# A change to a kernel

A Trainium2 kernel in raw Bass. Each change is traced through the code before it is run; then its result is given, and at the end why.

## The inputs

From the reference program:

~~~python
D_MODEL = 1024
BATCH = 1
SEQ = 256
DEPTH = 4
DEC_BATCH = 8
DEC_SEQ = 1
PAST_LEN = 256
PAGE_SIZE = 128
N_MIXERS = 3
N_RET_LAYERS = (DEPTH + 2) // 3
N_POOL_LAYERS = (DEPTH + 1) // 3
N_ATT_LAYERS = DEPTH // 3
RET_HEADS = 4
RET_DK = D_MODEL // RET_HEADS
RET_DV = 2 * D_MODEL // RET_HEADS
RET_CHUNK = 128
RET_IN = 2 * RET_HEADS * RET_DK + 2 * RET_HEADS * RET_DV
POOL_WINDOWS = (2, 4, 8, 16)
POOL_GROUPS = len(POOL_WINDOWS)
POOL_GW = D_MODEL // POOL_GROUPS
POOL_PREV = max(POOL_WINDOWS) - 1
ATT_GROUPS = ((128, 1), (512, 4), (2048, 16))
ATT_HEADS = 16
ATT_DH = D_MODEL // ATT_HEADS
ATT_IN = len(ATT_GROUPS) * 3 * ATT_HEADS * ATT_DH
FFN_HIDDEN = ((8 * D_MODEL + 3 * 256 - 1) // (3 * 256)) * 256
NORM_EPS = 1e-6
GN_EPS = 1e-5
NEG_INF = -1e30
kernel_name = 'hybrid_retention_pool_dilated_decoder_step'
_drawn_inputs = setup_inputs
def setup_inputs(seed: int = 0) -> dict:
    key = jax.random.key(seed)
    ks = jax.random.split(key, 16)
    d = D_MODEL
    def nrm(k, shape, scale=1.0):
        return jax.random.normal(k, shape, jnp.float32) * scale
    wb = [min(w, PAST_LEN) for (w, _) in ATT_GROUPS]
    return {
        'x_prompt': nrm(ks[0], (BATCH, SEQ, d)),
        'x_sample': nrm(ks[1], (DEC_BATCH, DEC_SEQ, d)),
        'state_ret': nrm(ks[2], (N_RET_LAYERS, DEC_BATCH, RET_HEADS, RET_DK, RET_DV)),
        'state_pool': nrm(ks[3], (N_POOL_LAYERS, DEC_BATCH, POOL_PREV, d)),
        'cache_kv_g0': nrm(ks[4], (N_ATT_LAYERS, DEC_BATCH, wb[0], 2, ATT_HEADS, ATT_DH)),
        'cache_kv_g1': nrm(ks[5], (N_ATT_LAYERS, DEC_BATCH, wb[1], 2, ATT_HEADS, ATT_DH)),
        'cache_kv_g2': nrm(ks[6], (N_ATT_LAYERS, DEC_BATCH, wb[2], 2, ATT_HEADS, ATT_DH)),
        'norm_gains': 1.0 + nrm(ks[7], (DEPTH, 4, d), 0.05),
        'w_in_ret': nrm(ks[8], (N_RET_LAYERS, d, RET_IN), d ** -0.5),
        'w_out_ret': nrm(ks[9], (N_RET_LAYERS, RET_HEADS * RET_DV, d), (RET_HEADS * RET_DV) ** -0.5),
        'w_grp_pool': nrm(ks[10], (N_POOL_LAYERS, POOL_GROUPS, POOL_GW, POOL_GW), POOL_GW ** -0.5),
        'scale_pool': 1.0 + nrm(ks[11], (N_POOL_LAYERS, d), 0.1),
        'w_in_attn': nrm(ks[12], (N_ATT_LAYERS, d, ATT_IN), d ** -0.5),
        'w_out_attn': nrm(ks[13], (N_ATT_LAYERS, d, d), d ** -0.5),
        'w_ffn_in': nrm(ks[14], (DEPTH, d, 2 * FFN_HIDDEN), d ** -0.5),
        'w_ffn_out': nrm(ks[15], (DEPTH, FFN_HIDDEN, d), FFN_HIDDEN ** -0.5),
    }
def setup_inputs(seed=0):
    import zlib
    import numpy as np
    out = dict(_drawn_inputs(seed))
    spreads = {}
    factors = {}
    for name, (base, spread) in spreads.items():
        noise = np.random.default_rng([zlib.crc32(name.encode()), seed]).standard_normal(out[name].shape)
        drawn = base * np.exp(spread * noise) if base else spread * noise
        out[name] = __import__('jax').numpy.asarray(drawn.astype(out[name].dtype))
    for name, factor in factors.items():
        out[name] = (out[name] * factor).astype(out[name].dtype)
    return out
~~~

## The kernel

This version passes the check below. Parts that the changes do not touch are left out, as marked.

~~~python
from contextlib import ExitStack
import numpy as np
import concourse.bass as bass
from concourse import mybir
F32 = mybir.dt.float32
F32R = mybir.dt.float32r
ALU = mybir.AluOpType
ACT = mybir.ActivationFunctionType
AX = mybir.AxisListType
P = 128
D = 1024
SEQ = 256
DECB = 8
T = SEQ + DECB
# ... lines 15 to 18 left out
RH, RDK, RDV = 4, 256, 512
# ... lines 20 to 24 left out
GAMMA = [1.0 - 2.0 ** (-5 - h) for h in range(RH)]
UC = 256
# ... lines 27 to 32 stand in the diff
    n = len(GROUPS) * AH
    return (2.0 ** (-8.0 * np.arange(1, n + 1) / n)).reshape(len(GROUPS), AH)
# ... lines 35 to 82 left out
def trunk(nc, io):
    (x_prompt, x_sample, state_ret, state_pool, cache0, cache1, cache2, gains_d, w_in_ret, w_out_ret,
     w_grp, scale_pool, w_in_attn, w_out_attn, w_ffn_in, w_ffn_out, t_base, t_ret, t_pool, t_att,
     y_prompt, y_sample, ret_p, ret_s, pool_p, pool_s, kv0_p, kv0_s, kv1_p, kv1_s, kv2_p, kv2_s) = io
# ... lines 87 to 90 left out
    where = {}
    for sub in range(N_SUB):
# ... lines 93 to 126 left out
    NU = len(units)
    size = [int(np.prod(u.shape[1:])) for u in units]
    on_pool = []
    for sub in range(N_SUB):
        end = where[sub + 1, "in"] if sub + 1 < N_SUB else NU
        whole = sub % 2 == 0 and sub // 2 % 3 == 0
        after = sub % 2 == 1 and sub // 2 % 3 == 0
# ... lines 134 to 138 left out
    for sub in range(N_SUB):
# ... lines 140 to 149 left out
    POOL_SUB, ATT_SUB = 2, 4
    def out_end(sub):
# ... lines 152 to 157 stand in the diff
    with ctx:
        def sb(name, shape, dt=F32, stack=ctx):
            return stack.enter_context(nc.sbuf_tensor(name, shape, dt))
        def sem(name):
            return ctx.enter_context(nc.semaphore(name))
        acc = ctx.enter_context(nc.psum_tensor("acc", [P, 4, 512], F32))
        mix = ctx.enter_context(nc.psum_tensor("mix", [P, 4, 512], F32))
# ... lines 165 to 174 left out
        std = sb("std", [P, T])
        rstd_post = sb("rstd_post", [P, T])
        rstd_pre = sb("rstd_pre", [P, T])
        warm = sb("warm", [P, 1])
        ident, ones = tbase[:, 0:P], tbase[:, P:2 * P]
        eps_rms, eps_gn = tbase[:, 2 * P:2 * P + 1], tbase[:, 2 * P + 1:2 * P + 2]
# ... lines 181 to 187 left out
        with ExitStack() as s:
            ro_hi = sb("ro_hi", [P, 16, T], F32R, s)
            ro_lo = sb("ro_lo", [P, 16, T], F32R, s)
            tret = sb("tret", [P, RET_TAB], F32, s)
            rq = sb("rq", [P, 2, 2, T], F32, s)
            rk = sb("rk", [P, 2, T], F32, s)
            rv = sb("rv", [P, 2, 2, T], F32, s)
            vrow = sb("vrow", [P, 2, RDV], F32, s)
            kz = sb("kz", [P, 2, RDK], F32, s)
# ... lines 197 to 209 stand in the diff
            pad = sb("pad", [P, 2, 2, 16 + SEQ], F32, s)
            wsum = sb("wsum", [P, 2, T], F32, s)
# ... lines 212 to 231 left out
        DT = tret[:, 0:RH * P].rearrange("p (h n) -> p h n", h=RH)
        XI = tret[:, RH * P:2 * RH * P].rearrange("p (h n) -> p h n", h=RH)
        zeta = tret[:, 2 * RH * P:2 * RH * P + RH]
# ... lines 235 to 241 stand in the diff
        dP, dst = sq[0:32, 6, 0:UC], sq[0:32, 7, 2 * P:2 * P + 4]
        dS = sq[:, 7, 0:64].rearrange("p (x b h) -> p x b h", x=2, b=DECB)
# ... lines 244 to 258 left out
        unit_done, half_done, acc_read = sem("unit_done"), sem("half_done"), sem("acc_read")
# ... lines 260 to 264 left out
        x_new, g_hi_ready, g_lo_ready = sem("x_new"), sem("g_hi_ready"), sem("g_lo_ready")
        x_squared, pre_summed = sem("x_squared"), sem("pre_summed")
# ... lines 267 to 281 stand in the diff
        g_silu = sem("g_silu")
        gn_sum, gn_mu, gn_cent, gn_sq, gn_sum2, gn_var, gn_std, gn_out = (
            sem("gn_sum"), sem("gn_mu"), sem("gn_cent"), sem("gn_sq"), sem("gn_sum2"), sem("gn_var"),
            sem("gn_std"), sem("gn_out"))
        ro_hi_ready, ro_lo_ready = sem("ro_hi_ready"), sem("ro_lo_ready")
# ... lines 287 to 343 left out
        def _(act):
            A = nc.scalar.activation
            def hi(u):
                if u >= NU:
                    return
                act.wait_ge(raw_landed[u % RAW], 16 * (u // RAW + 1))
                if u >= SPL:
                    act.wait_ge(unit_done, u - SPL + 1)
                A(w_hi[:, u % SPL, 0:size[u]], raw[:, u % RAW, 0:size[u]], ACT.Copy).then_inc(hi_split, 1)
# ... lines 353 to 373 left out
            def post_square(sub, p):
# ... lines 375 to 380 left out
                else:
                    A(warm[:], eps_rms, ACT.Sqrt)
                    for t in range(2):
# ... lines 384 to 387 left out
                        A(sq[:, 6 + t, :], acc[:, 2 * (pair % 2) + t, 0:T], ACT.Square,
                          scale=gains[:, 6 + t, 16:17] if sub == POOL_SUB else 1.0).then_inc(y_squared, 1)
            def post_std(sub):
                act.wait_ge(stat, 2 * sub + 2)
                A(std[:], mix[:, 0, 0:T], ACT.Sqrt, bias=eps_rms, scale=1.0 / D).then_inc(std_ready, 1)
                act.wait_ge(acc_read, pair_at[sub, "out"] + 4)
# ... lines 394 to 403 left out
            def ret_mixer(sub):
# ... lines 405 to 407 left out
                    act.wait_ge(unit_done, u0)
# ... lines 409 to 512 stand in the diff
                u0, uo = where[sub, "in"], where[sub, "out"]
                p0 = pair_at[sub, "in"]
                for j in range(KF // 2):
# ... lines 516 to 518 left out
                    act.wait_ge(acc_read, p0 + 2 * j + 1)
                    A(silu_gate[:, j % 2], gate[:, j % 2], ACT.Silu).then_inc(silu_done, 1)
                    hi(u0 + 2 * j + 3)
                    act.wait_ge(hid_ready, n + 1)
                    A(h_hi[:, 2 * j:2 * j + 2, :], hid[:, j % 2], ACT.Copy).then_inc(h_hi_ready, 1)
# ... lines 524 to 699 left out
        def _(dve):
# ... lines 701 to 706 left out
            def link(ins):
                dve.wait_ge(dve_step, mark(ins))
            def wide(ap, n):
                return ap.unsqueeze(1).broadcast_to([ap.shape[0], n, ap.shape[-1]])
# ... lines 711 to 736 left out
            def post_evac(sub, p, u):
                if p == 3:
                    dve.wait_ge(y_squared, 5 * sub + 3)
                    TT(sq[:, 0:2, :], sq[:, 0:2, :], sq[:, 4:6, :], ALU.add).then_inc(post_summed, 1)
                pair = pair_at[sub, "out"] + p
                if p < 3:
                    dve.wait_ge(unit_done, u + 1)
                if p == 3 or sub == POOL_SUB:
                    for t in range(2):
                        if p == 3:
                            dve.wait_ge(y_squared, 5 * sub + 4 + t)
                        dst, src = y[:, 2 * p + t, :], acc[:, 2 * (pair % 2) + t, 0:T]
                        if sub == POOL_SUB:
                            ins = TS(dst, src, gains[:, 2 * p + t, 16:17], None, ALU.mult)
                        else:
                            ins = nc.vector.tensor_copy(dst, src)
                    ins.then_inc(acc_read, 1)
                else:
                    nc.vector.tensor_copy(y[:, 2 * p:2 * p + 2, :], pair_bank(pair)).then_inc(acc_read, 1)
                if p == 2:
                    dve.wait_ge(y_squared, 5 * sub + 2)
                    link(TT(sq[:, 0:2, :], sq[:, 0:2, :], sq[:, 2:4, :], ALU.add))
# ... lines 759 to 800 left out
            pre_rest(0)
# ... lines 802 to 855 stand in the diff
                            dve.wait_ge(a_done, gh + 1)
# ... lines 857 to 896 stand in the diff
                for j in range(KF // 2):
# ... lines 898 to 901 left out
                    TT(gate[:, j % 2], pair_bank(p0 + 2 * j), wide(rstd_pre[:], 2), ALU.mult).then_inc(acc_read, 1)
# ... lines 903 to 906 left out
                    TT(up[:], pair_bank(p0 + 2 * j + 1), wide(rstd_pre[:], 2), ALU.mult).then_inc(acc_read, 1)
                    dve.wait_ge(acc_read, p0 + 2 * j + 2)
# ... lines 909 to 1078 left out
        def _(pool):
            TT = nc.gpsimd.tensor_tensor
            def lo(u):
# ... lines 1082 to 1084 left out
                TT(w_lo[:, u % SPL, 0:size[u]], raw[:, u % RAW, 0:size[u]],
                   w_hi[:, u % SPL, 0:size[u]].bitcast(F32), ALU.subtract).then_inc(lo_by_pool, 1)
            def ret_mixer(sub):
                r = ret_subs.index(sub)
# ... lines 1089 to 1110 stand in the diff
                for j in range(KF // 2):
                    lo(u0 + 2 * j + 2)
                    pool.wait_ge(h_hi_ready, (KF // 2) * lay + j + 1)
                    TT(h_lo[:, 2 * j:2 * j + 2, :], hid[:, j % 2], h_hi[:, 2 * j:2 * j + 2, :].bitcast(F32),
                       ALU.subtract).then_inc(h_lo_ready, 1)
# ... lines 1116 to 1146 left out
        def _(pe):
            MM, TR = nc.tensor.matmul, nc.tensor.transpose
            def proj(u, pair, x_hi, x_lo, ks, first=True, last=True, ready=None, at=0,
                     done=True, between=()):
                between = dict(enumerate(between))
                def part_over(j, k):
                    if k == len(ks) - 1 and ready is None and between.get(j):
                        between[j]()
                pe.wait_ge(hi_split, u + 1)
                if first and pair >= 2:
                    pe.wait_ge(acc_read, pair - 1)
                order = [(t, k) for t in range(2) for k in range(len(ks))]
                if ready is not None:
                    order = [(t, k) for k in range(len(ks)) for t in range(2)]
                for t, k in order:
                    if ready is not None and t == 0:
                        ready(ks[k])
                    o = (at + k) * UC + t * P
                    out, wh = acc[:, 2 * (pair % 2) + t, 0:T], w_hi[:, u % SPL, o:o + P]
                    MM(out, wh, x_hi[:, ks[k], :], start=first and k == 0, stop=False)
                    MM(out, wh, x_lo[:, ks[k], :], start=False, stop=False)
                    part_over(t, k)
                pe.wait_ge(lo_by_pool if on_pool[u] else lo_by_dve, lo_count[u])
                for t, k in order:
                    o = (at + k) * UC + t * P
                    ins = MM(acc[:, 2 * (pair % 2) + t, 0:T], w_lo[:, u % SPL, o:o + P], x_hi[:, ks[k], :],
                             start=False, stop=last and k == len(ks) - 1)
                    if t == 0:
                        part_over(2, k)
                if done:
                    ins.then_inc(unit_done, 1)
# ... lines 1178 to 1216 left out
            def column_sums(parts, signal):
                for j, (src, wait) in enumerate(parts):
                    if wait:
                        pe.wait_ge(*wait)
                    ins = MM(mix[:, 0, 0:T], ones, src, start=(j == 0), stop=(j == len(parts) - 1))
                ins.then_inc(signal, 1)
# ... lines 1223 to 1233 left out
            for k in range(KD):
# ... lines 1235 to 1239 left out
                TR(mix[:, k % 4, T:T + 17], sqf[0:17, D + k * P:D + (k + 1) * P], ident[0:17, 0:17])\
                    .then_inc(init_turned, 1)
# ... lines 1242 to 1285 stand in the diff
                            proj(ub + s, pb + s, g_hi, g_lo, KK, between=samples)
                        if s == 2:
                            pe.wait_ge(acc_read, pb + 2)
                            if gh:
                                pe.wait_ge(o_ready, 2 * gh)
# ... lines 1291 to 1294 left out
                            ins.then_inc(a_done, 1)
                        if s == 3:
# ... lines 1297 to 1309 stand in the diff
                            if h:
                                pe.wait_ge(st_updated, 32 * r + 8 * h)
                            for j, bank in enumerate((1, 3)):
                                for t in range(2):
                                    for c in range(2):
                                        TR(mix[:, bank, c * UC + t * P:c * UC + (t + 1) * P],
                                           rv[:, j, t, c * P:(c + 1) * P], ident)
# ... lines 1317 to 1327 stand in the diff
                                ins = MM(mix[:, 2 + kt, :], kz[:, 0, kt * P:(kt + 1) * P], vrow[:, 0, :],
                                         start=True, stop=True)
                            ins.then_inc(s0_done, 1)
# ... lines 1331 to 1333 left out
                            ins.then_inc(o_done, 1)
                            pe.wait_ge(s0_ready, gh + 1)
                            for kt in range(2):
# ... lines 1337 to 1343 stand in the diff
                                for kt in range(2):
                                    ins = MM(out, S0[:, kt, vt * P:(vt + 1) * P], q_xi[:, kt, :],
                                             start=False, stop=(kt == 1))
                            ins.then_inc(o_done, 1)
                            pe.wait_ge(o_done, 2 * gh + 2)
# ... lines 1349 to 1367 stand in the diff
                    for j in range(2):
                        if (p, j) == (3, 1):
                            proj_last(uo + 7, po + 3, ro_hi, ro_lo, list(range(8, 16)), first=False)
                        else:
                            proj(uo + 2 * p + j, po + p, ro_hi, ro_lo, list(range(8 * j, 8 * j + 8)),
                                 first=(j == 0), last=(j == 1))
            def ffn(sub):
                lay = sub // 2
                u0, uo = where[sub, "in"], where[sub, "out"]
                p0, po = pair_at[sub, "in"], pair_at[sub, "out"]
# ... lines 1378 to 1593 left out
~~~

## The check

Each version is built for the chip and then run in the instruction-level simulator with its race detector on. The run must end, and the outputs must be finite and agree with the reference within bounds. A version can fail by a data race, a semaphore race, a deadlock, NaN or inf, wrong values, a read of memory that it has not written, or a refusal by the build. The simulator fills memory that was never written with NaN and refuses most reads of bytes that still belong to an earlier tile. The race detector takes semaphore waits and drains, with what follows from them, as order. Queue order serves between TensorE's matmuls and transposes, except in the row-tile case below; on another engine it does not order a compute instruction's write after an earlier compute instruction's read, whatever the distance. It also counts as data races, when nothing orders them, two engines on one PSUM bank and 32-partition quadrant, reads included; two matmuls from different row tiles of one tiling mode into one bank and quadrant; and two Pool instructions in which different Q7 cores both read or both write the same 16 partitions, the cores being counted from each operand's start partition. A wait on an engine's compute instruction covers its earlier compute instructions. Most reads of SBUF or PSUM bytes last written under another tensor's name are refused, padding included.

## Change 1, to the kernel above

~~~diff
--- before.py
+++ after.py
@@ -27,6 +27,7 @@
 UMAX = 8 * UC
 RAW = 3
 SPL = 3
+ST = 5
 FO_K = ((0, 6), (6, 11), (11, 17), (17, 22))
 N_SUB = 2 * DEPTH
 def slopes():
@@ -152,6 +153,10 @@
         return where[sub + 1, "in"] if sub + 1 < N_SUB else NU
     def x_at(sub, k):
         return 5 * sub + (1, 2, 3, 3, 4, 4, 5, 5)[k]
+    def gn_cols(h, late=False):
+        if h < RH - 1:
+            return slice(0, T)
+        return slice(SEQ, T) if late else slice(0, SEQ)
     def gbase(sub):
         return KD * (sub - (1 if sub > POOL_SUB else 0))
     ctx = ExitStack()
@@ -197,13 +202,13 @@
             scoresT = sb("scoresT", [P, 2, P], F32, s)
             q_xi = sb("q_xi", [P, 2, P], F32, s)
             S0 = sb("S0", [P, 2, RDV], F32, s)
-            k_stack = sb("k_stack", [P, RDK], F32R, s)
             v_stack = sb("v_stack", [P, RDV], F32R, s)
-            k_one = sb("k_one", [P, 2, RDK], F32R, s)
+            sel = sb("sel", [P, DECB], F32R, s)
+            k_s = sb("k_s", [P, 2, 2, DECB], F32, s)
+            tq = sb("tq", [P, RDV], F32, s)
             gsq = sb("gsq", [P, 4, T], F32, s)
             grstd = sb("grstd", [P, T], F32, s)
-            st_in = sb("st_in", [P, 3, 2, RDV], F32, s)
-            st_out = sb("st_out", [P, 2, 2, RDV], F32, s)
+            st = sb("st", [P, ST, 2, RDV], F32, s)
         with ExitStack() as s:
             tpool = sb("tpool", [P, 4, T], F32, s)
             xn = sb("xn", [P, KD, T], F32, s)
@@ -235,7 +240,7 @@
         one_b = tret[:, 2 * RH * P + RH:RET_TAB]
         oT = y[:, :, :].rearrange("p (r v) t -> p r v t", r=2)
         gT = sq[:, :, :].rearrange("p (r v) t -> p r v t", r=2)
-        gstd, k_row = std, rstd_post[0:DECB, 0:RDK]
+        gstd = std
         av = sq[:, 0:2, :]
         akrow = sq[:, 4:6, 0:UC]
         dprod = sq[:, 2:4, 0:UC]
@@ -267,15 +272,14 @@
         silu_done, hid_ready = sem("silu_done"), sem("hid_ready")
         h_hi_ready, h_lo_ready = sem("h_hi_ready"), sem("h_lo_ready")
         tab_ret, stack_zeroed = sem("tab_ret"), sem("stack_zeroed")
-        st_landed = [sem(f"st_landed{i}") for i in range(3)]
-        st_stored = [sem(f"st_stored{i}") for i in range(2)]
-        k_one_ready, outer_done, st_updated, qs_done, os_ready = (
-            sem("k_one_ready"), sem("outer_done"), sem("st_updated"), sem("qs_done"), sem("os_ready"))
-        a_done, at_ready, tk_done, krow_ready, kz_ready = (
-            sem("a_done"), sem("at_ready"), sem("tk_done"), sem("krow_ready"), sem("kz_ready"))
-        tv_done, vrow_ready, k_stack_hi, k_stack_ready, v_stack_hi, v_stack_ready = (
-            sem("tv_done"), sem("vrow_ready"), sem("k_stack_hi"), sem("k_stack_ready"),
-            sem("v_stack_hi"), sem("v_stack_ready"))
+        st_landed = [sem(f"st_landed{i}") for i in range(ST)]
+        st_stored = [sem(f"st_stored{i}") for i in range(ST)]
+        st_scaled, sel_ready, vb_done, st_updated, t_first_ready, t_ready, qs_done, os_ready = (
+            sem("st_scaled"), sem("sel_ready"), sem("vb_done"), sem("st_updated"), sem("t_first_ready"),
+            sem("t_ready"), sem("qs_done"), sem("os_ready"))
+        a_done, at_ready, tk_done, kz_ready = sem("a_done"), sem("at_ready"), sem("tk_done"), sem("kz_ready")
+        tv_done, vrow_ready, v_stack_hi, v_stack_ready = (
+            sem("tv_done"), sem("vrow_ready"), sem("v_stack_hi"), sem("v_stack_ready"))
         s0_done, s0_ready, o_done, o_ready, s1_done, s1_ready, s1_stored = (
             sem("s0_done"), sem("s0_ready"), sem("o_done"), sem("o_ready"), sem("s1_done"),
             sem("s1_ready"), sem("s1_stored"))
@@ -409,104 +413,146 @@
                 act.dma_start(tret[:], t_ret).then_inc(tab_ret, 16)
                 def st_view(t, n):
                     return t[r, n % 8, n // 8].rearrange("(k p) v -> p k v", p=P)
-                def st_load(n):
-                    g = 32 * r + n
-                    act.dma_start(st_in[:, g % 3], st_view(state_ret, n)).then_inc(st_landed[g % 3], 16)
-                def st_move(n):
+                loaded, grown = [0], [0]
+                def load_to(end):
+                    for n in range(loaded[0], min(end, 32)):
+                        g = 32 * r + n
+                        if g >= ST:
+                            act.wait_ge(st_stored[g % ST], 16 * (g // ST))
+                            act.wait_ge(t_ready, g - ST + 1)
+                        act.dma_start(st[:, g % ST], st_view(state_ret, n)).then_inc(st_landed[g % ST], 16)
+                        loaded[0] = n + 1
+                def scale_to(end):
+                    for n in range(grown[0], min(end, 32)):
+                        g = 32 * r + n
+                        act.wait_ge(st_landed[g % ST], 16 * (g // ST + 1))
+                        A(st[:, g % ST], st[:, g % ST], ACT.Copy, scale=GAMMA[n // 8]).then_inc(st_scaled, 1)
+                        grown[0] = n + 1
+                def t_first(n):
                     g = 32 * r + n
                     act.wait_ge(st_updated, g + 1)
-                    act.dma_start(st_view(ret_s, n), st_out[:, g % 2]).then_inc(st_stored[g % 2], 16)
-                    if n + 3 < 32:
-                        st_load(n + 3)
-                for n in range(3):
-                    st_load(n)
+                    if g:
+                        act.wait_ge(qs_done, g)
+                    b = n % 8
+                    A(tq[:], st[:, g % ST, 0, :], ACT.Copy, scale=rq[:, n // 8 % 2, 0, SEQ + b:SEQ + b + 1])\
+                        .then_inc(t_first_ready, 1)
+                def store(n):
+                    g = 32 * r + n
+                    act.wait_ge(st_updated, g + 1)
+                    act.dma_start(st_view(ret_s, n), st[:, g % ST]).then_inc(st_stored[g % ST], 16)
+                load_to(ST)
                 def sample_out(gh, par):
                     act.wait_ge(qs_done, 8 * (gh + 1))
                     A(oT[:, par, :, SEQ:T], mix[:, 0, 0:32].rearrange("p (v b) -> p v b", v=4), ACT.Copy,
                       scale=1.0 / 16).then_inc(os_ready, 1)
-                def gn_square(gh):
-                    act.wait_ge(gn_cent, gh + 1)
-                    A(gsq[:], oT[:, gh % 2], ACT.Square).then_inc(gn_sq, 1)
-                def gn_sqrt(gh):
-                    act.wait_ge(gn_var, gh + 1)
-                    A(gstd[:], mix[:, 0, 0:T], ACT.Sqrt, bias=eps_gn, scale=1.0 / RDV).then_inc(gn_std, 1)
-                def ro_split(gh):
-                    act.wait_ge(gn_out, gh + 1)
-                    h = gh % RH
-                    A(ro_hi[:, 4 * h:4 * h + 4, :], oT[:, gh % 2], ACT.Copy).then_inc(ro_hi_ready, 1)
+                def gn_square(h, late=False):
+                    cols = gn_cols(h, late)
+                    act.wait_ge(gn_cent, 5 * r + h + late + 1)
+                    A(gsq[:, :, cols], oT[:, h % 2, :, cols], ACT.Square).then_inc(gn_sq, 1)
+                def gn_sqrt(h, late=False):
+                    cols = gn_cols(h, late)
+                    act.wait_ge(gn_var, 5 * r + h + late + 1)
+                    A(gstd[:, cols], mix[:, h // 3, cols], ACT.Sqrt, bias=eps_gn, scale=1.0 / RDV)\
+                        .then_inc(gn_std, 1)
+                def ro_split(h, late=False):
+                    cols = gn_cols(h, late)
+                    act.wait_ge(gn_out, 5 * r + h + late + 1)
+                    A(ro_hi[:, 4 * h:4 * h + 4, cols], oT[:, h % 2, :, cols], ACT.Copy).then_inc(ro_hi_ready, 1)
+                def gate_out(pb, s, par):
+                    act.wait_ge(acc_read, pb + s + 1)
+                    g2 = gT[:, par, 2 * (s - 4):2 * (s - 4) + 2, :]
+                    A(g2, g2, ACT.Silu).then_inc(g_silu, 1)
                 for h in range(RH):
                     gh, par = RH * r + h, h % 2
                     ub = u0 + 6 * h
                     pb = pair_at[sub, "in"] + 6 * h
-                    for s in range(6):
-                        if s >= 4:
-                            act.wait_ge(acc_read, pb + s + 1)
-                            g2 = gT[:, par, 2 * (s - 4):2 * (s - 4) + 2, :]
-                            A(g2, g2, ACT.Silu).then_inc(g_silu, 1)
-                        if h and s < 4:
-                            st_move(8 * (h - 1) + 2 * s)
+                    for s in range(4):
+                        n = 8 * (h - 1) + 2 * s
+                        if h:
+                            load_to(n + 4)
                         if h or s:
                             hi(ub + s + 2)
-                        if h and s < 4:
-                            st_move(8 * (h - 1) + 2 * s + 1)
+                        if h:
+                            if s:
+                                t_first(n - 1)
+                            store(n)
+                            load_to(n + 5)
+                            t_first(n)
+                            store(n + 1)
+                            scale_to(n + 4)
                         if s == 3:
-                            act.wait_ge(tk_done, gh + 1)
-                            A(k_row, mix[0:DECB, 2, 0:RDK], ACT.Copy).then_inc(krow_ready, 1)
                             if h == 0:
                                 act.wait_ge(tab_ret, 16 * (r + 1))
+                                A(sel[:], one_b, ACT.Copy).then_inc(sel_ready, 1)
+                                scale_to(2)
+                            act.wait_ge(tk_done, gh + 1)
                             A(kz[:], mix[:, 1, :].rearrange("p (c k) -> p c k", c=2), ACT.Copy,
                               scale=zeta[:, h:h + 1]).then_inc(kz_ready, 1)
-                        if h and s == 3:
-                            sample_out(gh - 1, 1 - par)
-                        if s == 4:
-                            act.wait_ge(tv_done, gh + 1)
-                            A(vrow[:, :, 0:UC], mix[:, 1, :].rearrange("p (c k) -> p c k", c=2), ACT.Copy)
-                            A(vrow[:, :, UC:2 * UC], mix[:, 3, :].rearrange("p (c k) -> p c k", c=2), ACT.Copy)\
-                                .then_inc(vrow_ready, 1)
-                            if h == 0:
-                                act.wait_ge(stack_zeroed, r + 1)
-                            act.wait_ge(krow_ready, gh + 1)
-                            A(k_stack[0:8, :], k_row, ACT.Copy)
-                            A(k_stack[32:40, :], k_row, ACT.Copy).then_inc(k_stack_hi, 1)
-                            A(v_stack[0:8, :], mix[0:DECB, 2, :], ACT.Copy)
-                            A(v_stack[64:72, :], mix[0:DECB, 2, :], ACT.Copy).then_inc(v_stack_hi, 1)
-                            if h:
-                                gn_square(gh - 1)
-                        if s == 5:
-                            if h:
-                                gn_sqrt(gh - 1)
-                            act.wait_ge(s0_done, gh + 1)
-                            if gh:
-                                act.wait_ge(s1_stored, 16 * gh)
-                            A(S0[:], mix[:, 2:4, :], ACT.Copy).then_inc(s0_ready, 1)
-                            if h >= 2:
-                                act.wait_ge(ro_lo_ready, gh - 1)
-                            for c in range(2):
-                                act.wait_ge(o_done, 2 * gh + c + 1)
-                                A(oT[:, par, :, c * P:(c + 1) * P],
-                                  mix[:, 1 - c, :].rearrange("p (v n) -> p v n", v=4), ACT.Copy).then_inc(o_ready, 1)
-                            if h:
-                                ro_split(gh - 1)
-                            act.wait_ge(s1_ready, gh + 1)
-                            act.dma_start(ret_p[r, 0, h].rearrange("(k p) v -> p k v", p=P), S0[:])\
-                                .then_inc(s1_stored, 16)
+                    if h:
+                        t_first(8 * h - 1)
+                    hi(ub + 6)
+                    if h:
+                        sample_out(gh - 1, 1 - par)
+                        load_to(8 * h + 4)
+                        gn_square(h - 1)
+                    gate_out(pb, 4, par)
+                    act.wait_ge(tv_done, gh + 1)
+                    A(vrow[:, :, 0:UC], mix[:, 1, :].rearrange("p (c k) -> p c k", c=2), ACT.Copy)
+                    A(vrow[:, :, UC:2 * UC], mix[:, 3, :].rearrange("p (c k) -> p c k", c=2), ACT.Copy)\
+                        .then_inc(vrow_ready, 1)
+                    if h == 0:
+                        act.wait_ge(stack_zeroed, r + 1)
+                    A(v_stack[0:8, :], mix[0:DECB, 2, :], ACT.Copy).then_inc(v_stack_hi, 1)
+                    hi(ub + 7)
+                    if h:
+                        load_to(8 * h + 5)
+                        gn_sqrt(h - 1)
+                    act.wait_ge(s0_done, gh + 1)
+                    if gh:
+                        act.wait_ge(s1_stored, 16 * gh)
+                    A(S0[:], mix[:, 2:4, :], ACT.Copy).then_inc(s0_ready, 1)
+                    if h >= 2:
+                        act.wait_ge(ro_lo_ready, 5 * r + h - 1)
+                    for c in range(2):
+                        act.wait_ge(o_done, 2 * gh + c + 1)
+                        A(oT[:, par, :, c * P:(c + 1) * P],
+                          mix[:, 1 - c, :].rearrange("p (v n) -> p v n", v=4), ACT.Copy).then_inc(o_ready, 1)
+                    gate_out(pb, 5, par)
+                    act.wait_ge(s1_ready, gh + 1)
+                    act.dma_start(ret_p[r, 0, h].rearrange("(k p) v -> p k v", p=P), S0[:]).then_inc(s1_stored, 16)
+                    if h:
+                        ro_split(h - 1)
+                    scale_to(8 * h + 3)
                 gh = RH * r + 3
                 uo = where[sub, "out"]
                 for b in range(DECB):
-                    st_move(24 + b)
-                    if b % 4 == 3:
-                        hi(uo + 2 + b // 4)
+                    n = 24 + b
+                    if b == 1:
+                        hi(uo + 2)
+                    if b == 5:
+                        hi(uo + 3)
+                    if b:
+                        t_first(n - 1)
+                    if b == 3:
+                        gn_square(3)
+                    if b == 6:
+                        gn_sqrt(3)
+                    store(n)
+                    load_to(n + 4)
+                    scale_to(n + 3)
+                t_first(31)
+                ro_split(3)
                 sample_out(gh, 1)
-                gn_square(gh)
-                gn_sqrt(gh)
-                ro_split(gh)
+                gn_square(3, True)
+                gn_sqrt(3, True)
+                ro_split(3, True)
                 for p, ahead in enumerate(((4,), (5,), (6, 7), (8, 9))):
                     for j in ahead:
                         hi(uo + j)
                     post_square(sub, p)
                 act.wait_ge(s1_stored, 16 * RH * (r + 1))
-                for j in range(2):
-                    act.wait_ge(st_stored[j], 16 * 16 * (r + 1))
+                for j in range(ST):
+                    act.wait_ge(st_stored[j], 16 * ((32 * (r + 1) - j + ST - 1) // ST))
                 post_std(sub)
             def ffn(sub):
                 lay = sub // 2
@@ -802,54 +848,63 @@
             def ret_mixer(sub):
                 r = ret_subs.index(sub)
                 u0 = where[sub, "in"]
-                def one_key(n):
+                def update(n):
                     g, b = 32 * r + n, n % 8
-                    if b == 0:
-                        dve.wait_ge(k_stack_ready, RH * r + n // 8 + 1)
-                    if g >= 2:
-                        dve.wait_ge(outer_done, g - 1)
-                    TS(k_one[:, g % 2, :], k_stack[:].bitcast(F32), one_b[:, b:b + 1], None, ALU.mult)\
-                        .then_inc(k_one_ready, 1)
-                def update(n):
-                    g = 32 * r + n
-                    dve.wait_ge(outer_done, g + 1)
-                    dve.wait_ge(st_landed[g % 3], 16 * (g // 3 + 1))
-                    if g >= 2:
-                        dve.wait_ge(st_stored[g % 2], 16 * (g // 2))
-                    STT(st_out[:, g % 2], st_in[:, g % 3], GAMMA[n // 8], mix[:, 2:4, :], ALU.mult, ALU.add)\
-                        .then_inc(st_updated, 1)
-                def gn_first(gh):
-                    o = oT[:, gh % 2]
-                    dve.wait_ge(o_ready, 2 * gh + 2)
-                    dve.wait_ge(os_ready, gh + 1)
-                    TT(gsq[:, 0:2, :], o[:, 0:2, :], o[:, 2:4, :], ALU.add).then_inc(gn_sum, 1)
-                def gn_center(gh):
-                    o = oT[:, gh % 2]
-                    dve.wait_ge(gn_mu, gh + 1)
-                    STT(o, wide(mix[:, 0, 0:T], 4), -1.0 / RDV, o, ALU.mult, ALU.add).then_inc(gn_cent, 1)
-                    dve.wait_ge(gn_sq, gh + 1)
-                    TT(gsq[:, 0:2, :], gsq[:, 0:2, :], gsq[:, 2:4, :], ALU.add).then_inc(gn_sum2, 1)
-                def gn_last(gh):
-                    o = oT[:, gh % 2]
-                    dve.wait_ge(gn_std, gh + 1)
-                    link(nc.vector.reciprocal(grstd[:], gstd[:]))
-                    link(TT(o, o, wide(grstd[:], 4), ALU.mult))
-                    dve.wait_ge(g_silu, 2 * gh + 2)
-                    TT(o, o, gT[:, gh % 2], ALU.mult).then_inc(gn_out, 1)
+                    dve.wait_ge(vb_done, g + 1)
+                    dve.wait_ge(st_scaled, g + 1)
+                    for kt in range(2):
+                        ins = STT(st[:, g % ST, kt, :], mix[:, 2 + g % 2, :], k_s[:, n // 8 % 2, kt, b:b + 1],
+                                  st[:, g % ST, kt, :], ALU.mult, ALU.add)
+                    ins.then_inc(st_updated, 1)
+                def t_last(n):
+                    g, b = 32 * r + n, n % 8
+                    dve.wait_ge(t_first_ready, g + 1)
+                    STT(tq[:], st[:, g % ST, 1, :], rq[:, n // 8 % 2, 1, SEQ + b:SEQ + b + 1], tq[:],
+                        ALU.mult, ALU.add).then_inc(t_ready, 1)
+                def gn_first(h, late=False):
+                    o, cols = oT[:, h % 2], gn_cols(h, late)
+                    dve.wait_ge(o_ready, 2 * (RH * r + h) + 2)
+                    if h < 3 or late:
+                        dve.wait_ge(os_ready, RH * r + h + 1)
+                    TT(gsq[:, 0:2, cols], o[:, 0:2, cols], o[:, 2:4, cols], ALU.add).then_inc(gn_sum, 1)
+                def gn_center(h, late=False):
+                    cols = gn_cols(h, late)
+                    o = oT[:, h % 2, :, cols]
+                    dve.wait_ge(gn_mu, 5 * r + h + late + 1)
+                    STT(o, wide(mix[:, h // 3, cols], 4), -1.0 / RDV, o, ALU.mult, ALU.add).then_inc(gn_cent, 1)
+                def gn_second(h, late=False):
+                    cols = gn_cols(h, late)
+                    dve.wait_ge(gn_sq, 5 * r + h + late + 1)
+                    TT(gsq[:, 0:2, cols], gsq[:, 0:2, cols], gsq[:, 2:4, cols], ALU.add).then_inc(gn_sum2, 1)
+                def gn_inverse(h, late=False):
+                    cols = gn_cols(h, late)
+                    dve.wait_ge(gn_std, 5 * r + h + late + 1)
+                    link(nc.vector.reciprocal(grstd[:, cols], gstd[:, cols]))
+                def gn_last(h, late=False):
+                    cols = gn_cols(h, late)
+                    o = oT[:, h % 2, :, cols]
+                    link(TT(o, o, wide(grstd[:, cols], 4), ALU.mult))
+                    dve.wait_ge(g_silu, 2 * (RH * r + h) + 2)
+                    TT(o, o, gT[:, h % 2, :, cols], ALU.mult).then_inc(gn_out, 1)
                 for h in range(RH):
                     gh, par = RH * r + h, h % 2
                     ub, pb = u0 + 6 * h, pair_at[sub, "in"] + 6 * h
-                    for s in range(6):
-                        if h and s < 4:
-                            n = 8 * (h - 1) + 2 * s
-                            if s == 0:
-                                one_key(n)
-                                one_key(n + 1)
-                            update(n)
-                            update(n + 1)
+                    def evac(s):
                         dst = (rq[:, par], rk[:], rv[:, 0], rv[:, 1], gT[:, par, 0:2, :], gT[:, par, 2:4, :])[s]
                         dve.wait_ge(unit_done, ub + s + 1)
                         TT(dst, pair_bank(pb + s), wide(rstd_pre[:], 2), ALU.mult).then_inc(acc_read, 1)
+                    for s in range(4):
+                        if h:
+                            n = 8 * (h - 1) + 2 * s
+                            update(n)
+                            if s:
+                                t_last(n - 1)
+                            update(n + 1)
+                            t_last(n)
+                        evac(s)
+                        if s == 1:
+                            dve.wait_ge(acc_read, pb + 2)
+                            nc.vector.tensor_copy(k_s[:, par], rk[:, :, SEQ:T])
                         if s == 2:
                             if h == 0:
                                 dve.wait_ge(tab_ret, 16 * (r + 1))
@@ -857,40 +912,54 @@
                             TT(q_xi[:], rq[:, par, :, P:2 * P], wide(XI[:, h, :], 2), ALU.mult)
                             TT(scoresT[:], mix[:, 1, 0:2 * P].rearrange("p (c n) -> p c n", c=2),
                                wide(DT[:, h, :], 2), ALU.mult).then_inc(at_ready, 1)
-                        if h and s < 3:
-                            one_key(n + 2)
-                            one_key(n + 3)
-                        if s == 4:
-                            if h:
-                                gn_first(gh - 1)
-                            dve.wait_ge(k_stack_hi, gh + 1)
-                            TT(k_stack[64:72, :], k_row, k_stack[0:8, :].bitcast(F32), ALU.subtract)
-                            TT(k_stack[96:104, :], k_row, k_stack[0:8, :].bitcast(F32), ALU.subtract)\
-                                .then_inc(k_stack_ready, 1)
-                            dve.wait_ge(v_stack_hi, gh + 1)
-                            TT(v_stack[32:40, :], mix[0:DECB, 2, :], v_stack[0:8, :].bitcast(F32), ALU.subtract)
-                            TT(v_stack[96:104, :], mix[0:DECB, 2, :], v_stack[0:8, :].bitcast(F32), ALU.subtract)\
-                                .then_inc(v_stack_ready, 1)
-                            if h:
-                                gn_center(gh - 1)
-                        if s == 5:
-                            if h:
-                                gn_last(gh - 1)
-                            dve.wait_ge(s1_done, gh + 1)
-                            STT(S0[:], S0[:], GAMMA[h] ** P, mix[:, 2:4, :], ALU.mult, ALU.add)\
-                                .then_inc(s1_ready, 1)
-                gh = RH * r + 3
-                one_key(24)
-                for b in range(DECB):
-                    if b < 7:
-                        one_key(25 + b)
-                    update(24 + b)
-                gn_first(gh)
-                gn_center(gh)
-                gn_last(gh)
-                uo = where[sub, "out"]
+                    if h:
+                        t_last(8 * h - 1)
+                        gn_first(h - 1)
+                        gn_center(h - 1)
+                    evac(4)
+                    if h:
+                        gn_second(h - 1)
+                    dve.wait_ge(v_stack_hi, gh + 1)
+                    TT(v_stack[32:40, :], mix[0:DECB, 2, :], v_stack[0:8, :].bitcast(F32), ALU.subtract)\
+                        .then_inc(v_stack_ready, 1)
+                    if h:
+                        gn_inverse(h - 1)
+                    evac(5)
+                    dve.wait_ge(s1_done, gh + 1)
+                    STT(S0[:], S0[:], GAMMA[h] ** P, mix[:, 2:4, :], ALU.mult, ALU.add).then_inc(s1_ready, 1)
+                    if h:
+                        gn_last(h - 1)
+                gn_first(3)
+                update(24)
+                update(25)
+                t_last(24)
+                gn_center(3)
+                update(26)
+                t_last(25)
+                update(27)
+                gn_second(3)
+                t_last(26)
+                update(28)
+                t_last(27)
+                update(29)
+                t_last(28)
+                update(30)
+                gn_inverse(3)
+                t_last(29)
+                update(31)
+                t_last(30)
+                gn_last(3)
+                t_last(31)
+                gn_first(3, True)
+                gn_center(3, True)
+                gn_second(3, True)
+                gn_inverse(3, True)
+                gn_last(3, True)
+                dve.wait_ge(ro_hi_ready, 5 * r + 5)
+                TT(ro_lo[:, 12:16, SEQ:T], oT[:, 1, :, SEQ:T], ro_hi[:, 12:16, SEQ:T].bitcast(F32), ALU.subtract)\
+                    .then_inc(ro_lo_ready, 1)
                 for p in range(4):
-                    post_evac(sub, p, uo + (2, 3, 5, 7)[p])
+                    post_evac(sub, p, where[sub, "out"] + (2, 3, 5, 7)[p])
             def ffn(sub):
                 lay = sub // 2
                 u0, uo, p0 = where[sub, "in"], where[sub, "out"], pair_at[sub, "in"]
@@ -1089,22 +1158,21 @@
                 u0 = where[sub, "in"]
                 if r:
                     pool.wait_ge(unit_done, u0)
-                nc.gpsimd.memset(k_stack[:].bitcast(F32), 0.0)
                 nc.gpsimd.memset(v_stack[:].bitcast(F32), 0.0).then_inc(stack_zeroed, 1)
-                def ro_lo_part(gh):
-                    h = gh % RH
-                    pool.wait_ge(ro_hi_ready, gh + 1)
-                    TT(ro_lo[:, 4 * h:4 * h + 4, :], oT[:, gh % 2], ro_hi[:, 4 * h:4 * h + 4, :].bitcast(F32),
-                       ALU.subtract).then_inc(ro_lo_ready, 1)
+                def ro_lo_part(h):
+                    cols = gn_cols(h)
+                    pool.wait_ge(ro_hi_ready, 5 * r + h + 1)
+                    TT(ro_lo[:, 4 * h:4 * h + 4, cols], oT[:, h % 2, :, cols],
+                       ro_hi[:, 4 * h:4 * h + 4, cols].bitcast(F32), ALU.subtract).then_inc(ro_lo_ready, 1)
                 for h in range(RH):
                     for s in range(6):
                         lo(u0 + 6 * h + s + 2)
                         if h and s == 5:
-                            ro_lo_part(RH * r + h - 1)
+                            ro_lo_part(h - 1)
                 for j in range(8):
                     lo(where[sub, "out"] + j + 2)
                     if j == 1:
-                        ro_lo_part(RH * r + 3)
+                        ro_lo_part(3)
             def ffn(sub):
                 lay = sub // 2
                 u0 = where[sub, "in"]
@@ -1242,44 +1310,55 @@
             def ret_mixer(sub):
                 r = ret_subs.index(sub)
                 u0 = where[sub, "in"]
-                def outer(n):
+                def spread(n):
                     g, gh = 32 * r + n, RH * r + n // 8
-                    if n % 8 == 0:
+                    b = n % 8
+                    if b == 0:
+                        pe.wait_ge(sel_ready, r + 1)
                         pe.wait_ge(v_stack_ready, gh + 1)
                         pe.wait_ge(s1_ready, gh + 1)
+                    if g > 1:
+                        pe.wait_ge(st_updated, g - 1)
+                    MM(mix[:, 2 + g % 2, :], sel[:, b:b + 1].broadcast_to([P, P]), v_stack[:],
+                       start=True, stop=True).then_inc(vb_done, 1)
+                def query(n):
+                    g, gh, b = 32 * r + n, RH * r + n // 8, n % 8
+                    if b == 0:
                         pe.wait_ge(o_ready, 2 * gh + 2)
-                    pe.wait_ge(k_one_ready, g + 1)
-                    if g:
-                        pe.wait_ge(st_updated, g)
-                    for kt in range(2):
-                        ins = MM(mix[:, 2 + kt, :], k_one[:, g % 2, kt * P:(kt + 1) * P], v_stack[:],
+                    pe.wait_ge(t_ready, g + 1)
+                    for vt in range(4):
+                        ins = MM(mix[:, 0, vt * 8 + b:vt * 8 + b + 1], tq[:, vt * P:(vt + 1) * P], ones[:, 0:1],
                                  start=True, stop=True)
-                    ins.then_inc(outer_done, 1)
-                def query(n):
-                    g, b = 32 * r + n, n % 8
-                    pe.wait_ge(st_updated, g + 1)
-                    for vt in range(4):
-                        for kt in range(2):
-                            ins = MM(mix[:, 0, vt * 8 + b:vt * 8 + b + 1],
-                                     st_out[:, g % 2, kt, vt * P:(vt + 1) * P],
-                                     rq[:, (n // 8) % 2, kt, SEQ + b:SEQ + b + 1], start=(kt == 0), stop=(kt == 1))
                     ins.then_inc(qs_done, 1)
                 def sample(n):
-                    if n % 8:
-                        query(n - 1)
-                    outer(n)
-                def gn_mean(gh):
-                    pe.wait_ge(os_ready, gh + 1)
-                    column_sums([(gsq[:, 0, :], (gn_sum, gh + 1)), (gsq[:, 1, :], None)], gn_mu)
-                def gn_variance(gh):
-                    pe.wait_ge(gn_cent, gh + 1)
-                    column_sums([(gsq[:, 0, :], (gn_sum2, gh + 1)), (gsq[:, 1, :], None)], gn_var)
+                    if n % 8 >= 2:
+                        query(n - 2)
+                    spread(n)
+                def gn_sum_of(h, late, wait, signal):
+                    cols = gn_cols(h, late)
+                    pe.wait_ge(wait, 5 * r + h + late + 1)
+                    for j in range(2):
+                        ins = MM(mix[:, h // 3, cols], ones, gsq[:, j, cols], start=(j == 0), stop=(j == 1))
+                    ins.then_inc(signal, 1)
+                def gn_mean(h, late=False):
+                    if h < 3 or late:
+                        pe.wait_ge(os_ready, RH * r + h + 1)
+                    gn_sum_of(h, late, gn_sum, gn_mu)
+                def gn_variance(h, late=False):
+                    pe.wait_ge(gn_cent, 5 * r + h + late + 1)
+                    gn_sum_of(h, late, gn_sum2, gn_var)
                 for h in range(RH):
                     gh, par = RH * r + h, h % 2
                     ub, pb = u0 + 6 * h, pair_at[sub, "in"] + 6 * h
                     for s in range(6):
                         n = 8 * (h - 1) + 2 * s
-                        samples = (lambda: sample(n), None, lambda: sample(n + 1)) if h and s < 4 else ()
+                        samples = ()
+                        if h and s < 4:
+                            samples = (lambda: sample(n), None, lambda: sample(n + 1))
+                        elif h and s == 4:
+                            samples = (lambda: query(8 * h - 1), None, lambda: gn_mean(h - 1))
+                        elif h:
+                            samples = (lambda: gn_variance(h - 1),)
                         if h == 0 and s == 0:
                             proj_two(sub)
                         elif h or s > 1:
@@ -1297,13 +1376,11 @@
                             pe.wait_ge(at_ready, gh + 1)
                             for kt in range(2):
                                 for c in range(2):
-                                    TR(mix[:, 1, c * UC + kt * P:c * UC + (kt + 1) * P],
-                                       rk[:, kt, c * P:(c + 1) * P], ident)
+                                    ins = TR(mix[:, 1, c * UC + kt * P:c * UC + (kt + 1) * P],
+                                             rk[:, kt, c * P:(c + 1) * P], ident)
+                            ins.then_inc(tk_done, 1)
                             if h:
-                                query(n + 1)
-                            for kt in range(2):
-                                ins = TR(mix[0:DECB, 2, kt * P:(kt + 1) * P], rk[:, kt, SEQ:T], ident)
-                            ins.then_inc(tk_done, 1)
+                                query(n)
                         if s == 4:
                             pe.wait_ge(acc_read, pb + 4)
                             pe.wait_ge(kz_ready, gh + 1)
@@ -1317,11 +1394,7 @@
                                     ins = TR(mix[0:DECB, 2, j * UC + t * P:j * UC + (t + 1) * P],
                                              rv[:, j, t, SEQ:T], ident)
                             ins.then_inc(tv_done, 1)
-                            if h:
-                                gn_mean(gh - 1)
                         if s == 5:
-                            if h:
-                                gn_variance(gh - 1)
                             pe.wait_ge(vrow_ready, gh + 1)
                             pe.wait_ge(v_stack_ready, gh + 1)
                             for kt in range(2):
@@ -1337,7 +1410,7 @@
                                 ins = MM(mix[:, 2 + kt, :], kz[:, 1, kt * P:(kt + 1) * P], vrow[:, 1, :],
                                          start=True, stop=True)
                             if h:
-                                pe.wait_ge(gn_std, gh)
+                                pe.wait_ge(gn_std, 5 * r + h)
                             for vt in range(4):
                                 out = mix[:, 0, vt * P:(vt + 1) * P]
                                 MM(out, vrow[:, 1, vt * P:(vt + 1) * P], scoresT[:, 1, :], start=True, stop=False)
@@ -1349,19 +1422,22 @@
                             pe.sem_inc(s1_done, 1)
                 uo, po = where[sub, "out"], pair_at[sub, "out"]
                 first_half, pieces = list(range(8)), (list(range(8, 12)), list(range(12, 16)))
-                pe.wait_ge(ro_lo_ready, RH * r + 2)
-                for p in range(2):
-                    n = 24 + 4 * p
-                    proj(uo + p, po + p, ro_hi, ro_lo, first_half, last=False,
-                         between=(lambda: sample(n), lambda: sample(n + 1), lambda: sample(n + 2)))
-                    sample(n + 3)
-                query(31)
-                pe.wait_ge(ro_lo_ready, RH * r + 3)
-                proj(uo + 2, po, ro_hi, ro_lo, pieces[0], first=False, last=False, done=False)
-                gn_mean(RH * r + 3)
-                proj(uo + 3, po + 1, ro_hi, ro_lo, pieces[0], first=False, last=False, done=False)
-                gn_variance(RH * r + 3)
-                pe.wait_ge(ro_lo_ready, RH * r + 4)
+                pe.wait_ge(ro_lo_ready, 5 * r + 2)
+                def second(n, part):
+                    sample(n)
+                    part(3)
+                proj(uo, po, ro_hi, ro_lo, first_half, last=False,
+                     between=(lambda: sample(24), lambda: second(25, gn_mean), lambda: sample(26)))
+                sample(27)
+                proj(uo + 1, po + 1, ro_hi, ro_lo, first_half, last=False,
+                     between=(lambda: sample(28), lambda: second(29, gn_variance), lambda: sample(30)))
+                sample(31)
+                pe.wait_ge(ro_lo_ready, 5 * r + 3)
+                proj(uo + 2, po, ro_hi, ro_lo, pieces[0], first=False, last=False, done=False,
+                     between=(lambda: query(30), None, lambda: query(31)))
+                proj(uo + 3, po + 1, ro_hi, ro_lo, pieces[0], first=False, last=False, done=False,
+                     between=(lambda: gn_mean(3, True), None, lambda: gn_variance(3, True)))
+                pe.wait_ge(ro_lo_ready, 5 * r + 5)
                 for p in range(2):
                     proj(uo + 2 + p, po + p, ro_hi, ro_lo, pieces[1], first=False, at=4)
                 for p in (2, 3):
~~~

### Trace

1. Hunks in order.
- `ST = 5`, and `gn_cols`: head 3 normalises columns 0:256 first and 256:264 later.
- SBUF: `k_stack`, `k_one`, `st_in` and `st_out` go; `sel`, `k_s`, `tq` and `st` come.
- `k_row` goes, and the semaphores are renamed.
- ACT: loads, GAMMA scaling in place, `t_first`, stores, group norm in five parts per layer.
- DVE: `update` from a spread v row, `t_last`, the `gn_*` pieces, a late `ro_lo`.
- Pool: one memset, and `ro_lo_part` with columns.
- PE: `spread` into bank 2 + g%2, `query` from `tq` and `ones`, sums in bank `h // 3`, `tk_done` moved, and a new tail.

2. Space per partition. Removed: 1024 + 2048 + 12288 + 8192 = 23552 bytes. Added: 32 + 128 + 2048 + 20480 = 22688. The stack shrinks, so no overflow.

3. Meaning of `spread`. The old product used `k_stack` rows at 0, 32, 64 and 96 masked by `one_b[:, b]`, so `one_b` picks rows b, 32+b, 64+b and 96+b. `v_stack` now holds hi at 0:8, lo at 32:40 and memset zeros elsewhere. `sel[:, b:b+1].broadcast_to([P, P])` as stationary therefore gives hi+lo of v_b on every partition. `update` computes v_b·k_s + GAMMA·state, since ACT has already scaled by GAMMA. `tq` is q0·st0 + q1·st1, and a matmul with `ones[:, 0:1]` sums partitions into the same `vt*8+b` column. The 1/16 scale remains. The algebra holds. The stationary has a step of 0 within a partition, which is an ordinary access pattern, and both operands are F32R. One PSUM input per STT is kept.

4. Is `k_s` read stale? `tensor_copy(k_s[:, par], rk...)` has no increment. The first `update` of that head waits `vb_done`; `spread` at b=0 waits `v_stack_ready`, a later DVE increment, which covers the copy. Its input `rk` is guarded by `acc_read, pb + 2`, which is evac(1). The same wait covers earlier reads of `k_s[par]`, two heads back. Closed.

5. `tq`. `t_first(g)` waits `st_updated` g+1 and `qs_done` g, so PE has read the old `tq` and `t_last(g-1)` is finished. `t_last` waits `t_first_ready`, which itself followed `st_updated`, so the DVE read of its own `st` write is ordered. `query` waits `t_ready` g+1. Reads of `rq` at offset n//8%2 end with `t_last(8h-1)` before `evac(4)`. The overwrite by evac(0) of head h+1 follows an `update` whose `vb_done` rests on a later `v_stack_ready`. Closed.

6. Slots of `st`. A load of g waits `st_stored[g%5]` ≥ 16·(g//5) and `t_ready` g-4. For g=5: slot 0 at 16 and t_last(0) done. For g=32: slot 2 needs 96, from g = 2, 7, 12, 17, 22, 27. The final drain at r=0 is (32-j+4)//5 = 7, 7, 6, 6, 6, total 32. Two DMAs never share a slot semaphore in flight. Closed.

7. PSUM banks. `spread(g)` waits `st_updated` ≥ g-1, so update g-2, the last reader of its bank, is finished. At head start it waits `s1_ready`, after DVE has read banks 2 and 3. The V transposes into 1, 3 and 2 wait `st_updated` 32r+8h and `kz_ready`. `S0` matmuls wait `v_stack_ready`, which follows `v_stack_hi`, so both readers of bank 2 are past. Bank 0: `query` at b=0 waits `o_ready` 2gh+2; `gn_mean` waits `os_ready`; the second O product waits `gn_std` 5r+h. For head 3 the sums use bank 1, last read at o copy c=0, and `gn_first` waits both `o_ready`. The late mean waits `os_ready`, issued by ACT after the early `gn_sqrt(3)`. Closed.

8. Deadlock, h=1. At s=0, `hi`, store(0), t_first(0), store(1), scale_to(4). DVE does update 0, update 1, t_last 0; items 0..2 were scaled in head 0. At s=1, load_to(6) needs store 0 and t_last 0. t_first(1) needs qs_done 1, given by `query(0)` at part 0 of proj(ub+1). store(2) needs spread(2), right behind. t_first(2) needs query(1) at part 2, which needs t_last(1), placed before update(3). store(3) follows spread(3). A middle trip has the same shape. At s=3, t_first(7) needs query(6), placed after `tk_done`; ACT waits `tk_done` for `kz` first, and PE needs nothing from `kz` before query(6). Closed.

9. Group norm of h-1 in head h. DVE t_last(8h-1), gn_first; PE query(8h-1) at part 0 of s=4, gn_mean at part 2; ACT sample_out comes before `gate_out` 4, so it does not wait on evac(4). gn_center, evac(4), gn_second waits `gn_sq`, which ACT issues before gate_out 4. PE gn_variance at part 0 of s=5, ACT gn_sqrt, DVE gn_inverse, evac(5). ACT issues gate_out 5 after the O copies, and DVE's evac(5) does not wait for it. No cycle.

10. Tail. PE: 24, 25, gn_mean, 26, then 27; then 28, 29, gn_variance, 30, then 31. DVE reaches gn_center after t_last(24), whose t_first is ACT's b=1; gn_second needs gn_square at b=3, preceded by t_first(26), which needs query(25) inside sample(27) and t_last(25); both precede. gn_variance then has gn_sum2. ACT b=6: t_first(29) needs query(28) in sample(30), and t_last(28) precedes update(30). gn_sqrt precedes store(30), and gn_inverse follows update(30). t_first(31) needs query(30) in proj(uo+2), whose only new gate, `ro_lo_ready` 5r+3, is head 2's part. Scaling: item 31 is loaded at b=4 and scaled at b=6. query(31) at part 2 needs lo(uo+2); Pool issues it before the head 3 part. Late mean and variance sit in proj(uo+3); lo(uo+3) also comes before `ro_lo_part(3)`. No cycle.

11. Does `ro_lo_ready` race, with Pool and DVE both incrementing? The DVE increment waits `ro_hi_ready` 5r+5, which depends on query(31), issued after PE's 5r+3 wait. ACT's waits at 5r+1 and 5r+2 are earlier still. The 5r+5 wait needs all five increments in any order. No wait can be met by the wrong one.

12. Reuse of `y` and `sq`. The late subtract reads `oT` half 1; `post_evac` overwrites it only after `unit_done` of units behind the 5r+5 wait. `post_square` follows `ro_split(3, True)`, hence `gn_out` and the last `gT` read. The early and late parts touch disjoint columns of `gsq`, `gstd` and `grstd`. The memset of `v_stack` waits `unit_done` u0 on the second layer and reaches ACT through `stack_zeroed`. `sel` is written before `sel_ready`, after `tab_ret`.

13. No fault is found. The riskiest new access is the unsignalled `k_s` copy, closed by `pe.wait_ge(v_stack_ready, gh + 1)` before `vb_done`; next is the tail order, closed by the placement of `t_last` before each following `update`. The remaining doubt is the step-0 F32R stationary, on which the Trainium skill states no ban. The forecast is a pass.

Verdict before the run: it passes the check (chance of passing: 85 in 100).

### Result

The version passed the check. It also gave the right result on a Trainium2 chip.

## Why change 1 passed

A near version failed with a data race:

~~~text
RaceCondition: Single-core race (core 0)
WRITE(st) without proper synchronization with prior op READ(st) which is Activation instruction #49, but this WRITE is only synchronized with Activation instructions through #41. The current op is SDMA packets on HWDGE queue of Activation (qActDynamicHW) engines 0,1,2,3,4,5,6,7,8,9,10,11,12,13,14,15 (#14 on engine 0).
Prior Instruction I-695 : ACT Activation wait:S[st_updated]>=1 out=[dt.float32@tq_set:[[512, 128], [1, 512]]] in=[dt.float32@st_set:[[5120, 128], [1, 512]], 0, dt.float32@rq_set+256:[[1056, 128], [1, 1]], 0] func=ActivationFunctionType.Copy  update:S[t_first_ready]++1
[cut]
~~~

From that version to this one:

~~~diff
--- before.py
+++ after.py
@@ -420,4 +420,5 @@
                         if g >= ST:
                             act.wait_ge(st_stored[g % ST], 16 * (g // ST))
+                            act.wait_ge(t_ready, g - ST + 1)
                         act.dma_start(st[:, g % ST], st_view(state_ret, n)).then_inc(st_landed[g % ST], 16)
                         loaded[0] = n + 1
~~~

The easiest place to break is the reuse of a slot of `st`. Slot 0 is read by `store(0)`, then by ACT in `t_first(0)` (`st[:, g % ST, 0, :]`) and by DVE in `t_last(0)` (`st[:, g % ST, 1, :]`). At head 1, s = 1, `load_to(6)` issues the load of item 5 into that slot. `act.wait_ge(st_stored[g % ST], 16 * (g // ST))` covers only the store, which waits `st_updated` and is issued before `t_first(0)`.

The near version lacks `act.wait_ge(t_ready, g - ST + 1)`. Its message names a DMA write of `st` against an ACT read that has `wait:S[st_updated]>=1`, writes `tq` and increments `t_first_ready`: that is `t_first(0)`. The writer is likely the load of item 5. The message says it was synchronized only through ACT instruction #41, while the read is #49, so standing later on the same queue gave no order.

With the line, item 5 waits `t_ready` ≥ 1. `t_last(0)` increments that after waiting `t_first_ready` ≥ 1, so both reads of the slot are finished. The deciding rule comes from the message and the stated check: a DMA issued from an engine's queue is ordered after that engine's earlier compute read only by a wait or a drain.

The trace in hindsight. The forecast was right. Step 6 decided it: it paired `st_stored` with `t_ready`, and for g = 5 required slot 0 at 16 and `t_last(0)` done. Its 96 for g = 32 and the drain 7, 7, 6, 6, 6 recount correctly, as do 23552 and 22688 bytes in step 2.

Step 10 is false in "scaled at b=6": `scale_to(n + 3)` reaches 32 at b = 5 (n = 29), so item 31 is scaled there, one trip after its load at b = 4. The no-cycle finding stands.

Step 13 ranked the `k_s` copy as the riskiest access, while the near run failed at the slot reuse closed in step 6. The result settles the doubt about the broadcast F32R stationary, which built and ran right on the chip too.

To carry over. When separate input and output buffers are merged into one ring updated in place, list every reader of a slot and check that the refilling DMA waits on the last compute read as well as on the store. A compute read issued earlier on the queue that issues the DMA does not count as ordered.
